# A change to a kernel

A Trainium2 kernel in raw Bass. Each change is traced through the code before it is run; then its result is given, and at the end why.

## The inputs

From the reference program:

~~~python
D_MODEL = 1024
BATCH = 1
SEQ = 512
DEPTH = 1
D_MIX = D_MODEL
D_A = D_MIX // 2
D_B = D_MIX - D_A
CHUNK = 128
H_A = 4
HD_A = D_A // H_A
H_B = 4
HD_B = D_B // H_B
CONV_W = 31
D_FF = 4 * D_MODEL
IN_COLS = 2 * D_A + 2 * D_B
EPS = 1e-6
HEAD_DIM = 64
DSA_HEADS = 8
DIFF_HEADS = 4
DIFF_DIM = 64
IDX_HEADS = 8
IDX_DIM = 64
TOPK_MAX = 256
D_FF_2 = 4 * D_MODEL
ROPE_THETA = 10000.0
Q_BLOCK = 128
NEG = -1e30
DSA_W = DSA_HEADS * HEAD_DIM
DIFF_W = DIFF_HEADS * 2 * DIFF_DIM
MIX_W = DSA_W + DIFF_W
IN_SIZES = (DSA_W, DSA_W, DSA_W,
            IDX_HEADS * IDX_DIM, IDX_DIM, IDX_HEADS,
            DIFF_W, DIFF_W, DIFF_W)
IN_COLS_2 = int(sum(IN_SIZES))
SPLIT_POINTS = tuple(int(v) for v in np.cumsum(IN_SIZES)[:-1])
f32 = jnp.float32
_drawn_inputs = setup_inputs
def setup_inputs(seed=0):
    out = dict(first_inputs(seed))
    for name, value in second_inputs(seed + 1).items():
        if name != "x":
            out[name + "_2"] = value
    return out
def setup_inputs(seed=0):
    import zlib
    import numpy as np
    out = dict(_drawn_inputs(seed))
    spreads = {}
    factors = {'sgu_ln_g': 9.54,
     'sgu_ln_b': 23.607,
     'conv_ln_b': 3.391,
     'g_post_mix_2': 3.989,
     'g_pre_mlp_2': 12.617,
     'g_post_mlp_2': 45.136,
     'g_diff_sub_2': 12.129,
     'lambda_q1_2': 43.528,
     'lambda_k1_2': 200.0,
     'lambda_q2_2': 2.781,
     'sgu_b': 3.059}
    for name, (base, spread) in spreads.items():
        noise = np.random.default_rng([zlib.crc32(name.encode()), seed]).standard_normal(out[name].shape)
        drawn = base * np.exp(spread * noise) if base else spread * noise
        out[name] = __import__('jax').numpy.asarray(drawn.astype(out[name].dtype))
    for name, factor in factors.items():
        out[name] = (out[name] * factor).astype(out[name].dtype)
    return out
~~~

## The kernel

This version passes the check below. Parts that the changes do not touch are left out, as marked.

~~~python
from contextlib import ExitStack
import math
import numpy as np
import concourse.bass as bass
from concourse import mybir
F32 = mybir.dt.float32
F32R = mybir.dt.float32r
ALU = mybir.AluOpType
ACT = mybir.ActivationFunctionType
P = 128
D = 1024
S = 512
KT = D // P
TB = S // P
FF = 4 * D
FT = FF // P
FH = FT // 2
TAPS = 31
PAD = TAPS - 1
HEADS = 8
HD = 64
TOPK = 128
DIFF_HEADS = 4
EPS = 1e-6
NEG = -1e30
TAKEN = -3e38
LAM_INIT = 0.8 - 0.6 * math.exp(0.0)
IDX_SCALE = (8 ** -0.5) * (64 ** -0.5)
ATT_SCALE = 64 ** -0.5
SLOTS = 4
POOL_TILES = 2
C_GLU = 0
C_V = C_GLU + 8
C_U = C_V + 4
C_OUT1 = C_U + 4
C_FF1 = C_OUT1 + 8
C_IDXK = C_FF1 + 4 * FH
C_QI = C_IDXK + 1
C_QD = C_QI + 4
C_KD = C_QD + 4
C_VD = C_KD + 4
C_VA = C_VD + 4
C_QA = C_VA + 4
C_KA = C_QA + 4
C_OUT2 = C_KA + 4
C_FF2 = C_OUT2 + 8
CHUNKS = C_FF2 + 4 * FH
E_V, E_U, E_OUT1 = 8, 12, 16
E_FF1 = E_OUT1 + 16
E_P2 = E_FF1 + 2 * FH
E_VD = E_P2 + 13
E_VA = E_VD + 4
E_QA = E_VA + 4
E_OUT2 = E_QA + 8
E_FF2 = E_OUT2 + 16
DIFF_TILES = DIFF_HEADS * TB
TILES = DIFF_TILES + HEADS * TB
FILL_FROM = 21
STEPS_AFTER = (2, 1, 2, 1, 2, 1, 1, 1)
def pieces_at(n):
    if n < FILL_FROM:
        return range(0)
    doubled = (24, 28, 32, 36)
    first = n - FILL_FROM + sum(d < n for d in doubled)
    return range(first, first + 1 + (n in doubled))
def tile_of(n):
    if n < DIFF_TILES:
        return True, n // TB, n % TB
    return False, (n - DIFF_TILES) // TB, n % TB
def score_tile(n):
    return 2 * n if n < DIFF_TILES else DIFF_TILES + n
COLS = {}
_at = 0
for _name, _n in (("norm1", 8), ("norm2", 8), ("final", 8), ("pre_mix", 8), ("post_mix", 8),
# ... lines 75 to 78 left out
NCOLS = _at
ROW_LNG, ROW_LNB, ROW_BS, ROW_LAM = 0, S, 2 * S, 3 * S
NROWS = 3 * S + 4 * HD
def build(nc, a):
    ctx = ExitStack()
    with ctx:
        place = [nc.sbuf_base + (-nc.sbuf_base) % 64]
        def size(shape):
            return 4 * int(np.prod(shape[1:]))
        def at(name, shape, dt, offset):
            return nc.alloc_sbuf_tensor_at(name, shape, dt, offset=offset)
        def sb(name, shape, dt=F32):
            offset = place[0]
            place[0] += size(shape) + (-size(shape)) % 32
            return at(name, shape, dt, offset)
        def sem(name):
            return ctx.enter_context(nc.semaphore(name))
        x = sb("x", [P, KT, S])
        xh = sb("xh", [P, KT, S], F32R)
# ... lines 98 to 113 left out
        ss = sb("ss", [P, S])
# ... lines 115 to 146 left out
        vd = at("vd", [P, TB, 512], F32, ul_at + 8192)
# ... lines 148 to 150 left out
        ym = at("ym", [P, KT, S], F32, uh_at + 8192)
# ... lines 152 to 161 left out
        kept = [tmb[0], tmb[1], rb, ss]
        assert behind + 16384 <= nc.sbuf_usable_end, (behind + 16384, nc.sbuf_usable_end)
        bank = [ctx.enter_context(nc.psum_tensor(f"bank{i}", [P, S], F32)) for i in range(8)]
        NB = bank[7]
# ... lines 166 to 169 left out
        high_ready, split_ready, chunk_done = sem("high_ready"), sem("split_ready"), sem("chunk_done")
# ... lines 171 to 174 left out
        xh_ready, xl_ready, sq_ready, sq_added = sem("xh_ready"), sem("xl_ready"), sem("sq_ready"), sem("sq_added")
        evacuated, down_out = sem("evacuated"), sem("down_out")
# ... lines 177 to 187 left out
        natural_done, even_out_done = sem("natural_done"), sem("even_out_done")
# ... lines 189 to 196 left out
        scores_done, shifted, exp_done, probs_ready, turned, pT_ready, pv_done, o_kept = (
            sem("scores_done"), sem("shifted"), sem("exp_done"), sem("probs_ready"), sem("turned"),
            sem("pT_ready"), sem("pv_done"), sem("o_kept"))
# ... lines 200 to 202 left out
        def col(name, k, n=1):
            return cols[:, COLS[name] + k:COLS[name] + k + n]
# ... lines 205 to 247 left out
            def high(c):
                nc.gpsimd.tensor_scalar(wh[c][:], raw[c][:], 1.0, 1.0, ALU.mult, ALU.mult).then_inc(high_ready, 1)
            def low(c):
                nc.gpsimd.tensor_tensor(wl[c][:], raw[c][:], wh[c][:].bitcast(F32), ALU.subtract
                                        ).then_inc(split_ready, 1)
# ... lines 253 to 260 left out
            def split_rounds(first, last):
                with pool.Fori(first, last) as i:
                    for c in range(SLOTS):
                        pool.wait_ge(raw_loaded[c], i * 16 + 16)
                        pool.wait_ge(chunk_done, i * SLOTS + (c - SLOTS + 1))
                        pool.sem_inc(slot_open, 1)
                        high(c)
                        pool.wait_ge(high_ready, i * SLOTS + (c + 1))
                        low(c)
            def split_chunk(n):
                pool.wait_ge(raw_loaded[n % SLOTS], 16 * (n // SLOTS + 1))
                pool.wait_ge(chunk_done, n - SLOTS + 1)
                high(n % SLOTS)
                pool.wait_ge(high_ready, n + 1)
                low(n % SLOTS)
            def glu(j):
                pool.wait_ge(sig_ready, j + 1)
                pool.wait_ge(glu_ready, j)
                nc.gpsimd.tensor_tensor(gpad[:, j, PAD:], gpad[:, j, PAD:], tmb[j][:], ALU.mult).then_inc(glu_ready, 1)
            def head_low(h):
                pool.wait_ge(mixb_high, h + 1)
                nc.gpsimd.tensor_tensor(ul[:, 4 + h], tmb[2 + h % 2][:], uh[:, 4 + h].bitcast(F32), ALU.subtract
                                        ).then_inc(mixb_low, 1)
            def v_shift():
                for t in range(TB):
                    pool.wait_ge(v_gained, t + 1)
                    nc.gpsimd.tensor_tensor(vg[:, t], vg[:, t], rows[:, ROW_LNB:ROW_LNB + S], ALU.add
                                            ).then_inc(v_done, 1)
# ... lines 289 to 311 left out
        def _(pe):
            mm = nc.tensor.matmul
            def three(out, wh_, wl_, mh, ml, start, stop):
                mm(out, wh_, mh, start=start, stop=False)
                mm(out, wh_, ml, start=False, stop=False)
                return mm(out, wl_, mh, start=False, stop=stop)
            def chunk_transposed(s, out, mh, ml, operand=None, tiles0=0, start=True, stop=True, halfway=None):
                for k in range(8):
                    if operand is not None:
                        pe.wait_ge(operand[0], operand[1] + k + 1)
                    ks = slice(k * P, k * P + P)
                    last = three(out, wh[s][:, ks], wl[s][:, ks], mh[:, tiles0 + k], ml[:, tiles0 + k],
                                 start and k == 0, stop and k == 7)
                    if k == 3 and halfway is not None:
                        halfway()
                last.then_inc(chunk_done, 1)
# ... lines 328 to 362 left out
            def norm_sums(i, src, which, ready, count, src2=None):
                if i >= 1:
                    pe.wait_ge(bc_used, i)
                pe.wait_ge(ready, count)
                for t in range(TB):
                    last = mm(NB[:, t:t + 1], src[:, t * P:t * P + P], inv[:, which:which + 1], start=True, stop=True)
                if src2 is not None:
                    for t in range(TB):
                        last = mm(NB[:, 4 + t:5 + t], src2[:, t * P:t * P + P], inv[:, which:which + 1],
                                  start=True, stop=True)
                last.then_inc(sums_done, 1)
            def norm_spread(i):
                pe.wait_ge(diag_ready, i + 1)
                mm(NB[:], ones[:], diag[:].rearrange("p a b -> p (a b)"), start=True, stop=True).then_inc(bc_done, 1)
            def conv_center(h):
                if h:
                    pe.wait_ge(cm_ready, h)
                pe.wait_ge(conv_step, (h + 1) * TAPS)
                mm(bank[4][:], center[:], conv_a[:, h % 2], start=True, stop=False)
                mm(bank[4][:], center[:], conv_o[:, h % 2], start=False, stop=True).then_inc(centered, 1)
            def mix_tokens(h):
                if h == 0:
                    pe.wait_ge(sguw_masked, 1)
                    pe.wait_ge(v_done, TB)
                if h >= 2:
                    pe.wait_ge(mix_used, h - 1)
                out = bank[5 + h % 2]
                for c in range(TB):
                    mm(out[:, c * P:c * P + P], vg[:, c, h * P:h * P + P], sguw[:, h], start=True, stop=False)
                    last = mm(out[:, c * P:c * P + P], ones[0:1, :], rows[0:1, ROW_BS + h * P:ROW_BS + h * P + P],
                              start=False, stop=True)
                last.then_inc(mixed, 1)
# ... lines 395 to 418 left out
            def out1(side, m, ks):
                n = C_OUT1 + 4 * side + m
                pe.wait_ge(split_ready, n + 1)
                for o in range(2):
                    out = 2 * m + o
                    b = (0, 1, 2, 3, 5, 6, 2, 3)[out] if side else out % 4
                    if ks[0] == 0 and side and m == 2:
                        pe.wait_ge(mix_used, 4)
                    elif ks[0] == 0:
                        pe.wait_ge(evacuated, E_OUT1 + (out + 5 if side else out - 3))
                    for k in ks:
                        pe.wait_ge((mixa_low, mixb_low)[side], k + 1)
                        ws = slice(k * 256 + o * P, k * 256 + o * P + P)
                        last = three(bank[b][:], wh[n % SLOTS][:, ws], wl[n % SLOTS][:, ws],
                                     uh[:, 4 * side + k], ul[:, 4 * side + k], k == 0, k == 3)
                if ks[-1] == 3:
                    last.then_inc(chunk_done, 1)
            for m in range(4):
                out1(0, m, range(4))
# ... lines 438 to 494 left out
            def project(n, u, operand=None):
                pe.wait_ge(split_ready, n + 1)
                pe.wait_ge(evacuated, E_P2 + u - 3)
                chunk_transposed(n % SLOTS, bank[u % 4][:], xh, xl, operand=operand)
            def logits(i0):
                for i in range(i0, i0 + 4):
                    tb, h = 1 + i // HEADS, i % HEADS
                    N = (tb + 1) * P
# ... lines 503 to 512 left out
                    mm(bank[4 + i % 4][:, 0:N], qi[r, h // 2, tb * P:tb * P + P], ki[r, 0:N],
                       start=True, stop=True).then_inc(logit_done, 1)
            project(C_IDXK, 0, operand=(xl_ready, 2 * KT))
            norm_sums(6, ss, 0, sq_added, 4 * KT, src2=ss2)
# ... lines 517 to 523 left out
            for t in range(TB):
                last = nc.tensor.transpose(bank[6][:, t * 32:t * 32 + 32], tmp[3][64:96, t * P:t * P + P],
                                           ident[64:96, 64:96])
            last.then_inc(wi_transposed, 1)
            project(C_QI + 3, 4)
            project(C_QD, 5)
# ... lines 530 to 535 left out
            def scores(n):
                diff, h, tb = tile_of(n)
                N = (tb + 1) * P
# ... lines 539 to 546 left out
                for g in ((2 * h, 2 * h + 1) if diff else (h,)):
# ... lines 548 to 551 left out
                    mm(bank[4 + i % 2][:, 0:N], q[r, g // 2, tb * P:tb * P + P], k[r, g // 2, 0:N],
                       start=True, stop=True).then_inc(scores_done, 1)
            def turn(n):
                diff, h, tb = tile_of(n)
                pe.wait_ge(probs_ready, n + 1)
                if n == DIFF_TILES:
                    pe.wait_ge(evacuated, E_OUT2)
                elif n:
                    pe.wait_ge(pT_ready, n if diff else n - 1)
                out = bank[3 if diff or n % 2 else 0]
                for j in range(tb + 1):
                    last = nc.tensor.transpose(out[:, j * P:j * P + P], probs[2 * (n % 3)][:, j * P:j * P + P], ident[:])
                last.then_inc(turned, 1)
            def values(n):
                diff, h, tb = tile_of(n)
                if diff:
                    out, v, cs = bank[6][:], vd, slice(h * P, h * P + P)
                    if tb == 0 and h:
                        pe.wait_ge(o_kept, h)
                else:
                    pair = h // 2
                    out = bank[(1, 6)[pair % 2]][64 * (h % 2):64 * (h % 2) + 64]
                    v, cs = va, slice(h * HD, h * HD + HD)
                    if tb == 0 and h == 2:
                        pe.wait_ge(o_kept, DIFF_HEADS)
                    elif tb == 0 and h % 2 == 0 and h:
                        pe.wait_ge(xl_ready, 3 * KT + 4 + pair - 1)
                pe.wait_ge(pT_ready, n + 1)
                for j in range(tb + 1):
                    last = mm(out[:, tb * P:tb * P + P], v[:, j, cs], pT[n % 2][:, j * P:j * P + P],
                              start=j == 0, stop=j == tb)
                last.then_inc(pv_done, 1)
            def out2_part(o, k, slot, out):
                pe.wait_ge(xl_ready, 3 * KT + (k + 4) % 8 + 1)
                ws = slice(k % 4 * 256 + o % 2 * P, k % 4 * 256 + o % 2 * P + P)
                return three(out[:], wh[slot][:, ws], wl[slot][:, ws], xh[:, k], xl[:, k], k % 4 == 0, k % 4 == 3)
            def out2_piece(piece):
                o, k = divmod(piece, 4)
                n = C_OUT2 + o // 2
                if k == 0:
# ... lines 592 to 595 left out
                    if o >= 2:
                        pe.wait_ge(evacuated, E_OUT2 + o - 1)
                last = out2_part(o, 4 + k, n % SLOTS, bank[(2, 7)[o % 2]])
                if k == 3:
                    last.then_inc(chunk_done if o % 2 else even_out_done, 1)
            def step(n):
                if n + 2 <= DIFF_TILES:
                    scores(n + 2)
                if DIFF_TILES < n + 3 < TILES:
                    scores(n + 3)
                for piece in pieces_at(n):
                    out2_piece(piece)
                if 0 <= n < TILES:
                    turn(n)
                if n >= 1:
                    values(n - 1)
                if n % 4 == 1 and 1 <= n // 4 <= DIFF_HEADS:
                    h = n // 4 - 1
                    norm_sums(8 + h, sq[h % 2], 1, head_sq, 5 + h)
                if n % 4 == 3 and 1 <= n // 4 <= DIFF_HEADS:
                    norm_spread(8 + n // 4 - 1)
            step(-2)
            step(-1)
            n = 0
            for c, steps in enumerate(STEPS_AFTER):
                pe.wait_ge(split_ready, C_QA + c + 1)
                pe.wait_ge(evacuated, E_QA + max(c - 2, 0))
                chunk_transposed((C_QA + c) % SLOTS, bank[c % 3][:], xh, xl)
                for _ in range(steps):
                    step(n)
                    n += 1
            for m in range(n, TILES + 1):
                step(m)
            def out2(m, ks):
                n = C_OUT2 + 4 + m
                pe.wait_ge(split_ready, n + 1)
                if m == 1 and ks[0] == 0:
                    pe.wait_ge(evacuated, E_OUT2 + 8)
                for o in (2 * m, 2 * m + 1):
                    if m >= 2:
                        pe.wait_ge(evacuated, E_OUT2 + 8 + o - 3)
                    for k in ks:
                        last = out2_part(o, k, n % SLOTS, bank[o % 4])
                if ks[-1] == 3:
                    last.then_inc(chunk_done, 1)
            out2(0, range(3))
            out2(1, range(3))
            out2(0, range(3, 4))
            out2(1, range(3, 4))
            out2(2, range(4))
            out2(3, range(4))
            norm_sums(12, ss, 0, sq_added, 5 * KT)
            norm_spread(12)
            feed_forward(C_FF2, E_FF2, 16, 4 * KT, 2 * FH, 13, 6 * KT, True)
            pe.wait_ge(bc_used, 14)
            pe.wait_ge(sq_added, 7 * KT - 1)
            pe.wait_ge(sq_ready, 7 * KT)
            for t in range(TB):
                ts = slice(t * P, t * P + P)
                mm(NB[:, t:t + 1], ss[:, ts], inv[:, 0:1], start=True, stop=False)
                last = mm(NB[:, t:t + 1], sq[1][:, ts], inv[:, 0:1], start=False, stop=True)
            last.then_inc(sums_done, 1)
            norm_spread(14)
        @block.scalar
        def _(act):
            A = nc.scalar.activation
            act.dma_start(cols[:], a["cols"]).then_inc(cols_loaded, 16)
            def norm_sd(i):
                act.wait_ge(sums_done, i + 1 if i < 7 else i)
                A(sd[:, 0:TB], NB[:, 0:TB], ACT.Sqrt, bias=eps[:]).then_inc(sd_ready, 1)
            def norm_rb(i, out, first=None):
                act.wait_ge(bc_done, i + 1)
                if first is not None:
                    act.wait_ge(*first)
                A(out[:], NB[:], ACT.Copy).then_inc(bc_used, 1)
            squares = [0]
            def square(src, scale=1.0):
                i = squares[0]
                if i >= 2:
                    act.wait_ge(sq_added, i - 1)
                A(sq[i % 2][:], src, ACT.Square, scale=scale).then_inc(sq_ready, 1)
                squares[0] += 1
            act.wait_ge(cols_loaded, 16)
            act.wait_ge(consts_ready, 11)
            for k in range(KT):
                act.wait_ge(x_loaded[k], 16)
                A(xh[:, k], x[:, k], ACT.Copy, scale=col("norm1", k)).then_inc(xh_ready, 1)
                square(x[:, k])
            act.dma_start(sguw[:], a["sguw"]).then_inc(sguw_loaded, 16)
# ... lines 685 to 687 left out
            def sigmoid(j):
                act.wait_ge(evacuated, 2 * j + 2)
                A(tmb[j][:], tmp[j][:], ACT.Sigmoid).then_inc(sig_ready, 1)
            def head_in(h):
                act.wait_ge(centered, h + 1)
                if h >= 2:
                    act.wait_ge(bc_used, h)
                    act.wait_ge(sums_done, h)
                A(cm[:, h % 2], bank[4][:], ACT.Copy).then_inc(cm_ready, 1)
                act.wait_ge(cm_ready, h + 1)
                if h < 2:
                    act.wait_ge(sq_added, KT)
                A(sq[h % 2][:], cm[:, h % 2], ACT.Square).then_inc(head_sq, 1)
            def head_out(h):
                act.wait_ge(bc_used, h + 2)
                if h >= 2:
                    act.wait_ge(mixb_low, h - 1)
                else:
                    act.wait_ge(glu_ready, h + 3)
                A(tmb[2 + h % 2][:], tmp[2 + h % 2][:], ACT.Silu, scale=col("conv_g", h), bias=col("conv_lb", h)
                  ).then_inc(silu_ready, 1)
                act.wait_ge(silu_ready, h + 1)
                A(uh[:, 4 + h], tmb[2 + h % 2][:], ACT.Copy).then_inc(mixb_high, 1)
            def u_gelu(j):
                act.wait_ge(evacuated, E_U + j + 1)
                A(ug[:, j], tmp[j % 2][:], ACT.Gelu).then_inc(u_ready, 1)
            def v_gelu(t):
                if t < 3:
                    act.wait_ge(natural_done, t + 1)
                else:
                    act.wait_ge(chunk_done, C_V + 4)
                A(vg[:, t], bank[t][:], ACT.Gelu, scale=rn1[:, t:t + 1]).then_inc(evacuated, 1)
            def a_high(h):
                act.wait_ge(mix_used, h + 1)
                A(uh[:, h], tmb[h % 2][:], ACT.Copy).then_inc(mixa_high, 1)
            sigmoid(0)
            sigmoid(1)
# ... lines 725 to 751 left out
            for k in range(KT):
                act.wait_ge(evacuated, E_OUT1 + 8 + k + 1)
                A(xh[:, k], x[:, k], ACT.Copy, scale=col("norm2", k)).then_inc(xh_ready, 1)
                if k == 0:
                    act.wait_ge(sums_done, 5)
# ... lines 757 to 761 left out
            def hidden(e0, u0):
                for h in range(2):
                    with act.Fori(0, FH // 4) as r:
                        for c in range(4):
                            act.wait_ge(evacuated, r * 4 + (e0 + h * FH + c + 1))
                            if u0 or h:
                                act.wait_ge(ul_ready, r * 4 + (u0 + h * FH + c - 3))
                            A(tmb[c][:], tmp[c][:], ACT.Square).then_inc(square_ready, 1)
                            A(uh[:, bass.ds(r * 4 + c, 1), :].rearrange("p a n -> p (a n)"), tmp[c][:], ACT.Square
                              ).then_inc(uh_ready, 1)
            hidden(E_FF1, 0)
            act.wait_ge(gain_ready, 1)
            for k in range(KT):
                act.wait_ge(down_out, 8 + k + 1)
                A(xh[:, k], x[:, k], ACT.Copy, scale=fgp[:, k:k + 1]).then_inc(xh_ready, 1)
                square(x[:, k])
                square(x[:, k], scale=col("final", k))
# ... lines 779 to 785 left out
            def move_rope(g, dst, m):
                act.wait_ge(rope_ready, g + 1)
                for hh in range(4):
                    for part in range(2):
                        p0 = 64 * (hh % 2) + 32 * part
                        act.dma_start(dst[p0:p0 + 32, 2 * m + hh // 2], ropey[32 * hh:32 * hh + 32, g % 2, part]
                                      ).then_inc(rope_moved[g % 2], 16)
# ... lines 793 to 796 left out
            act.wait_ge(wi_transposed, 1)
            A(wnat[:].rearrange("p a b -> p (a b)"), bank[6][:, 0:P], ACT.Copy).then_inc(wnat_ready, 1)
            move_rope(0, qi, 0)
            move_rope(1, qi, 1)
            def relu(i0):
                for i in range(i0, i0 + 4):
                    N = (2 + i // HEADS) * P
                    act.wait_ge(logit_done, i + 1)
                    if i >= 4:
                        act.wait_ge(score_step, i - 3)
                    else:
                        act.wait_ge(sq_added, 4 * KT)
                    A(relus[i % 4][:, 0:N], bank[4 + i % 4][:, 0:N], ACT.Relu).then_inc(relu_out, 1)
            def natural(dst, n0, before):
                for t in range(TB):
                    if t < 3:
                        act.wait_ge(natural_done, before + t + 1)
                    else:
                        act.wait_ge(chunk_done, n0 + 4)
                    A(dst[:, t], bank[(1 + t) % 4][:], ACT.Copy, scale=rn1[:, t:t + 1]).then_inc(evacuated, 1)
            relu(0)
            move_rope(2, qd, 0)
# ... lines 819 to 828 left out
            def exp(n):
                diff, h, tb = tile_of(n)
                N = (tb + 1) * P
                for e in range(2 if diff else 1):
                    slot = 2 * (n % 3) + e
                    act.wait_ge(shifted, score_tile(n) + e + 1)
                    A(probs[slot][:, 0:N], probs[slot][:, 0:N], ACT.Exp, scale=-1.0, bias=soft[:, slot:slot + 1],
                      accum_out=soft[:, 8 + slot:9 + slot]).then_inc(exp_done, 1)
            def keep_turned(n):
                diff, h, tb = tile_of(n)
                N = (tb + 1) * P
                act.wait_ge(turned, n + 1)
                if n >= 2:
                    act.wait_ge(pv_done, n - 1)
                else:
                    act.wait_ge(score_step, 24)
                A(pT[n % 2][:, 0:N], bank[3 if diff or n % 2 else 0][:, 0:N], ACT.Copy).then_inc(pT_ready, 1)
            def keep_output(h):
                act.wait_ge(pv_done, 4 * (h + 1))
                if h == 0:
                    act.wait_ge(ki_moved, 64)
                    act.wait_ge(rope_ready, 6)
                if h >= 2:
                    act.wait_ge(sums_done, 6 + h)
                A(kept[h][:], bank[6][:], ACT.Copy).then_inc(o_kept, 1)
                act.wait_ge(o_kept, h + 1)
                A(sq[h % 2][:], kept[h][:], ACT.Square).then_inc(head_sq, 1)
            def step(n):
                if 0 <= n < TILES:
                    keep_turned(n)
                if n + 2 < TILES:
                    exp(n + 2)
                for piece in pieces_at(n):
                    o, k = divmod(piece, 4)
                    if k == 3:
                        if o % 2:
                            act.wait_ge(chunk_done, C_OUT2 + o // 2 + 1)
                        else:
                            act.wait_ge(even_out_done, o // 2 + 1)
                        A(ym[:, o], bank[(2, 7)[o % 2]][:], ACT.Copy).then_inc(evacuated, 1)
                if n % 4 == 0 and 1 <= n // 4 <= DIFF_HEADS:
                    keep_output(n // 4 - 1)
                if n % 4 == 1 and 1 <= n // 4 <= DIFF_HEADS:
                    norm_sd(8 + n // 4 - 1)
                if DIFF_TILES + 2 <= n < DIFF_TILES + 6:
                    h = n - DIFF_TILES - 2
                    act.wait_ge(chunk_done, C_OUT2)
                    act.wait_ge(bc_used, 9 + h)
                    A(xh[:, 4 + h], kept[h][:], ACT.Copy).then_inc(xh_ready, 1)
                if n > DIFF_TILES and n % 8 == 0:
                    pair = (n - DIFF_TILES) // 8 - 1
                    act.wait_ge(pv_done, n)
                    A(xh[:, pair], bank[(1, 6)[pair % 2]][:], ACT.Copy).then_inc(xh_ready, 1)
            step(-2)
            step(-1)
            n = 0
            for c, steps in enumerate(STEPS_AFTER):
                for _ in range(steps):
                    step(n)
                    n += 1
                if c == 7:
                    step(n)
                    n += 1
                if c % 2:
                    if c == 5:
                        act.wait_ge(logit_done, 24)
                    move_rope(6 + c // 2, (qa, ka)[c // 4], c // 2 % 2)
            for m in range(n, TILES + 1):
                step(m)
            for k in range(KT):
                act.wait_ge(evacuated, E_OUT2 + 8 + k + 1)
                if k == 0:
                    act.wait_ge(sums_done, 11)
                square(ym[:, k])
                if k == KT - 1:
                    norm_sd(12)
                A(ym[:, k], ym[:, k], ACT.Copy, scale=col("post_mix", k)).then_inc(ym_gained, 1)
            norm_rb(12, rb, first=(y_scaled, 1))
            for k in range(KT):
                act.wait_ge(x4_step, k + 1)
                A(xh[:, k], x[:, k], ACT.Copy, scale=col("pre_mlp", k)).then_inc(xh_ready, 1)
                square(x[:, k])
            norm_sd(13)
            norm_rb(13, rb)
            hidden(E_FF2, 2 * FH)
            for k in range(KT):
                act.wait_ge(down_out, 24 + k + 1)
                square(y[:, k])
                if k < KT - 1:
                    A(y[:, k], y[:, k], ACT.Copy, scale=col("post_mlp", k)).then_inc(y_gained, 1)
            norm_sd(14)
            A(y[:, KT - 1], y[:, KT - 1], ACT.Copy, scale=col("post_mlp", KT - 1)).then_inc(y_gained, 1)
            norm_rb(14, rb, first=(result_step, 2))
        @block.vector
        def _(dve):
            V = nc.vector
            chain = [0]
            def link(ins):
                chain[0] += 1
                ins.then_inc(dve_chain, 1)
                dve.wait_ge(dve_chain, chain[0])
            def mul(out, p, q):
                return V.tensor_tensor(out, p, q, ALU.mult)
            squares = [0]
            lows = [0]
            def add_square(acc, first):
                i = squares[0]
                dve.wait_ge(sq_ready, i + 1)
                if first:
                    V.tensor_copy(acc[:], sq[i % 2][:]).then_inc(sq_added, 1)
                else:
                    dve.wait_ge(sq_added, i)
                    V.tensor_tensor(acc[:], acc[:], sq[i % 2][:], ALU.add).then_inc(sq_added, 1)
                squares[0] += 1
            def low_part(k, src, gain):
                dve.wait_ge(xh_ready, lows[0] + 1)
                V.scalar_tensor_tensor(out=xl[:, k], in0=src, scalar=gain, in1=xh[:, k].bitcast(F32),
                                       op0=ALU.mult, op1=ALU.subtract).then_inc(xl_ready, 1)
                lows[0] += 1
            def low_of(k, src):
                dve.wait_ge(xh_ready, lows[0] + 1)
                V.tensor_tensor(xl[:, k], src, xh[:, k].bitcast(F32), ALU.subtract).then_inc(xl_ready, 1)
                lows[0] += 1
            def spread(i, r):
                if i:
                    dve.wait_ge(bc_done, i)
                V.tensor_tensor(diag[:], ident[:].unsqueeze(1).to_broadcast([P, TB, P]),
                                r.unsqueeze(2).to_broadcast([P, TB, P]), ALU.mult).then_inc(diag_ready, 1)
            def norm_diag(i, keep=None):
                dve.wait_ge(sd_ready, i + 1)
                if i:
                    dve.wait_ge(diag_ready, i)
                link(V.reciprocal(rn[:, 0:TB], sd[:, 0:TB]))
                if keep is not None:
                    link(V.tensor_copy(keep[:], rn[:, 0:TB]))
                spread(i, rn[:, 0:TB])
# ... lines 965 to 971 left out
            def value(j):
                dve.wait_ge(chunk_done, C_GLU + 2 * j + 1)
                mul(gpad[:, j, PAD:], bank[(2 * j) % 4][:], rb[:]).then_inc(evacuated, 1)
            def gate(j):
                dve.wait_ge(chunk_done, C_GLU + 2 * j + 2)
                mul(tmp[j][:], bank[(2 * j + 1) % 4][:], rb[:]).then_inc(evacuated, 1)
            def glu(j):
                dve.wait_ge(sig_ready, j + 1)
                mul(gpad[:, j, PAD:], gpad[:, j, PAD:], tmb[j][:]).then_inc(glu_ready, 1)
            steps = [0]
            def conv(taps):
                for i in range(steps[0], steps[0] + taps):
                    j, t = divmod(i, TAPS)
                    if t == 0:
                        dve.wait_ge(glu_ready, j + 1)
                        if j >= 2:
                            dve.wait_ge(centered, j - 1)
                    acc = (conv_o if t % 2 else conv_a)[:, j % 2]
                    src = gpad[:, j, t:t + S]
                    w = col("conv_w", j * TAPS + t)
                    if t == 0:
                        ins = V.tensor_scalar(acc, src, w, col("conv_b", j), ALU.mult, ALU.add)
                    elif t == 1:
                        ins = V.tensor_scalar(acc, src, w, None, ALU.mult)
                    else:
                        dve.wait_ge(conv_step, i - 1)
                        ins = V.scalar_tensor_tensor(out=acc, in0=src, scalar=w, in1=acc, op0=ALU.mult, op1=ALU.add)
                    ins.then_inc(conv_step, 1)
                steps[0] += taps
            def u_scale(j):
                dve.wait_ge(chunk_done, C_U + j + 1)
                dve.wait_ge(evacuated, E_U)
                if j >= 2:
                    dve.wait_ge(u_ready, j - 1)
                else:
                    dve.wait_ge(sig_ready, 4)
                mul(tmp[j % 2][:], bank[j % 4][:], rb[:]).then_inc(evacuated, 1)
            def head_scale(h):
                dve.wait_ge(bc_done, h + 2)
                if h >= 2:
                    dve.wait_ge(silu_ready, h - 1)
                mul(tmp[2 + h % 2][:], cm[:, h % 2], NB[:]).then_inc(bc_used, 1)
            def head_low(h):
                dve.wait_ge(mixb_high, h + 1)
                dve.wait_ge(mixb_low, h)
                V.tensor_tensor(ul[:, 4 + h], tmb[2 + h % 2][:], uh[:, 4 + h].bitcast(F32), ALU.subtract
                                ).then_inc(mixb_low, 1)
            def v_moments(t):
                dve.wait_ge(evacuated, E_V + t + 1)
                link(V.bn_stats(stats[:, t, 0:6], vg[:, t]))
                V.bn_aggr(mvs[:, t, 0:2], stats[:, t, 0:6]).then_inc(v_stats, 1)
            def v_factors():
                dve.wait_ge(v_std, 1)
                link(V.reciprocal(mvs[:, :, 3:4], mvs[:, :, 2:3]))
                link(mul(mvs[:, :, 5:6], mvs[:, :, 0:1], mvs[:, :, 3:4]))
                V.tensor_scalar(mvs[:, :, 4:5], mvs[:, :, 5:6], -1.0, None, ALU.mult).then_inc(v_factor, 1)
            def v_gain(t):
                dve.wait_ge(v_normed, t + 1)
                mul(vg[:, t], vg[:, t], rows[:, ROW_LNG:ROW_LNG + S]).then_inc(v_gained, 1)
            def gated(h):
                dve.wait_ge(mixed, h + 1)
                dve.wait_ge(u_ready, h + 1)
                if h >= 2:
                    dve.wait_ge(mixa_low, h - 1)
                mul(tmb[h % 2][:], bank[5 + h % 2][:], ug[:, h]).then_inc(mix_used, 1)
            def gated_low(h):
                dve.wait_ge(mixa_high, h + 1)
                V.tensor_tensor(ul[:, h], tmb[h % 2][:], uh[:, h].bitcast(F32), ALU.subtract).then_inc(mixa_low, 1)
            def out1(k, side):
                dve.wait_ge(chunk_done, C_OUT1 + 4 * side + k // 2 + 1)
                if side:
                    dve.wait_ge(evacuated, E_OUT1 + KT)
                b = (0, 1, 2, 3, 5, 6, 2, 3)[k] if side else k % 4
                V.tensor_tensor(x[:, k], bank[b][:], x[:, k], ALU.add).then_inc(evacuated, 1)
            value(0)
            gate(0)
# ... lines 1048 to 1085 left out
            u_scale(3)
            conv(2)
            gated(0)
            gated(1)
            gated_low(0)
            gated(2)
            gated_low(1)
            gated(3)
            conv(1)
            gated_low(2)
            gated_low(3)
            rest = 4 * TAPS - steps[0]
            conv(rest - 16)
            out1(0, 0)
            out1(1, 0)
            norm_diag(3)
            conv(4)
            out1(2, 0)
            out1(3, 0)
            head_scale(2)
            conv(8)
            out1(4, 0)
            out1(5, 0)
            conv(4)
            out1(6, 0)
            out1(7, 0)
            norm_diag(4)
            head_scale(3)
            head_low(3)
            for k in range(0, KT, 2):
                for j in (k, k + 1):
                    out1(j, 1)
                for j in (k, k + 1):
                    low_part(j, x[:, j], col("norm2", j))
                    add_square(ss, j == 0)
            norm_diag(5)
            dve.wait_ge(bc_used, 6)
            def hidden(h, e0, u0, up0):
                with dve.Fori(0, FH // 4) as r:
                    for c in range(4):
                        dve.wait_ge(chunk_done, r * 4 + (up0 + c + 1))
                        if u0 or h:
                            dve.wait_ge(uh_ready, r * 4 + (u0 + h * FH + c - 3))
                        V.scalar_tensor_tensor(out=tmp[c][:], in0=bank[c][:], scalar=0.0, in1=rb[:], op0=ALU.max,
                                               op1=ALU.mult).then_inc(evacuated, 1)
                        dve.wait_ge(uh_ready, r * 4 + (u0 + h * FH + c + 1))
                        V.tensor_tensor(ul[:, bass.ds(r * 4 + c, 1), :].rearrange("p a n -> p (a n)"), tmb[c][:],
                                        uh[:, bass.ds(r * 4 + c, 1), :].rearrange("p a n -> p (a n)").bitcast(F32),
                                        ALU.subtract).then_inc(ul_ready, 1)
            def down_loop(dn0, acc, add, done0):
                with dve.Fori(0, 4) as r:
                    for o in range(2):
                        dve.wait_ge(chunk_done, r * 4 + (dn0 + 2 * o + 2))
                        dst = acc[:, bass.ds(r * 2 + o, 1), :].rearrange("p a n -> p (a n)")
                        if add:
                            V.tensor_tensor(dst, bank[4 + o][:], dst, ALU.add).then_inc(down_out, 1)
                        else:
                            V.tensor_copy(dst, bank[4 + o][:]).then_inc(down_out, 1)
            def down_tile(k, dn0, acc, done0):
                dve.wait_ge(chunk_done, dn0 + 2 * k + 2)
                dve.wait_ge(down_out, done0)
                V.tensor_tensor(acc[:, k], bank[4 + k % 2][:], acc[:, k], ALU.add).then_inc(down_out, 1)
            hidden(0, E_FF1, 0, C_FF1)
            down_loop(C_FF1 + FH, x, True, 0)
            hidden(1, E_FF1, 0, C_FF1 + 2 * FH)
            link(V.tensor_scalar(diff_gain[:], col("diff_g", 0), 1.0 - LAM_INIT, None, ALU.mult))
            mul(fgp[:], col("final", 0, 8), col("pre_mix", 0, 8)).then_inc(gain_ready, 1)
            dve.wait_ge(gain_ready, 1)
            for k in range(KT):
# ... lines 1155 to 1182 left out
            dve.wait_ge(lam_dots, 2)
            dve.wait_ge(chunk_done, C_IDXK + 1)
            b0 = bank[0]
            link(mul(tmp[0][0:32, :], b0[0:32, :], cosr[0:32, :]))
# ... lines 1187 to 1189 left out
            link(mul(tmp[1][0:32, :], b0[0:32, :], sinr[0:32, :]))
            V.tensor_tensor(tmb[1][0:32, :], tmp[0][0:32, :], tmp[1][0:32, :], ALU.add).then_inc(ki_ready, 1)
            V.scalar_tensor_tensor(out=tmp[3][64:96, :], in0=b0[64:96, :], scalar=IDX_SCALE, in1=rb[64:96, :],
                                   op0=ALU.mult, op1=ALU.mult).then_inc(evacuated, 1)
            def rope_first(g, n, first):
                dve.wait_ge(chunk_done, n + 1)
                if g:
                    dve.wait_ge(rope_ready, g)
                else:
                    dve.wait_ge(ki_ready, 1)
                mul(tmp[0][:], first[:], cosr[:]).then_inc(rope_step, 1)
                mul(tmb[3][:], first[:], sinr[:]).then_inc(evacuated, 1)
            def rope_second(g, n, second):
                dve.wait_ge(chunk_done, n + 2)
                mul(tmp[1][:], second[:], sinr[:]).then_inc(rope_step, 1)
                mul(tmp[2][:], second[:], cosr[:]).then_inc(evacuated, 1)
            def rope_join(g, out0):
                if g >= 2:
                    dve.wait_ge(rope_moved[g % 2], 128 * (g // 2))
                dve.wait_ge(rope_step, 3 * g + 2)
                V.tensor_tensor(ropey[:, g % 2, 0], tmp[0][:], tmp[1][:], ALU.subtract).then_inc(rope_step, 1)
                dve.wait_ge(evacuated, out0 + 2)
                dve.wait_ge(rope_step, 3 * g + 3)
                V.tensor_tensor(ropey[:, g % 2, 1], tmp[2][:], tmb[3][:], ALU.add).then_inc(rope_ready, 1)
            def early_rope(g):
                rope_first(g, C_QI + 2 * g, bank[(2 * g + 1) % 4])
                rope_second(g, C_QI + 2 * g, bank[(2 * g + 2) % 4])
                rope_join(g, E_P2 + 1 + 2 * g)
            def index_scores(i0):
                for i in range(i0, i0 + 4):
                    tb, h = 1 + i // HEADS, i % HEADS
                    N = (tb + 1) * P
# ... lines 1222 to 1235 left out
            def top(rounds):
                for _ in range(rounds):
                    for q in range(3):
                        N = (q + 2) * P
# ... lines 1240 to 1242 left out
                    for q in range(3):
                        N = (q + 2) * P
# ... lines 1245 to 1270 left out
            def shift(n):
                diff, h, tb = tile_of(n)
                N = (tb + 1) * P
# ... lines 1274 to 1283 left out
            def normalise(n):
                diff, h, tb = tile_of(n)
                N = (tb + 1) * P
# ... lines 1287 to 1291 left out
                if diff:
# ... lines 1293 to 1296 left out
                    V.scalar_tensor_tensor(out=p, in0=probs[slot + 1][:, 0:N], scalar=soft[:, f + 2:f + 3],
                                           in1=p, op0=ALU.mult, op1=ALU.add).then_inc(probs_ready, 1)
                else:
                    dve.wait_ge(exp_done, score_tile(n) + 1)
                    link(V.reciprocal(soft[:, f:f + 1], soft[:, 8 + slot:9 + slot]))
                    V.tensor_scalar(p, p, soft[:, f:f + 1], None, ALU.mult).then_inc(probs_ready, 1)
            def step(n):
                if 0 <= n < TILES:
                    normalise(n)
                if n + 2 < TILES:
                    shift(n + 2)
                if n % 4 == 2 and 1 <= n // 4 <= DIFF_HEADS:
                    norm_diag(8 + n // 4 - 1)
                if n % 4 == 0 and 2 <= n // 4 <= DIFF_HEADS + 1:
                    h = n // 4 - 2
                    dve.wait_ge(bc_done, 9 + h)
                    V.scalar_tensor_tensor(out=kept[h][:], in0=kept[h][:], scalar=diff_gain[:], in1=NB[:],
                                           op0=ALU.mult, op1=ALU.mult).then_inc(bc_used, 1)
                if DIFF_TILES + 3 <= n < DIFF_TILES + 7:
                    h = n - DIFF_TILES - 3
                    dve.wait_ge(bc_used, 9 + h)
                    low_of(4 + h, kept[h][:])
                if n > DIFF_TILES + 8 and n % 8 == 1:
                    pair = (n - DIFF_TILES) // 8 - 1
                    low_of(pair, bank[(1, 6)[pair % 2]][:])
            step(-2)
            step(-1)
            n = 0
            for c, steps in enumerate(STEPS_AFTER):
                for _ in range(steps):
                    step(n)
                    n += 1
                g = 6 + c // 2
                if c % 2:
                    rope_second(g, C_QA + c - 1, bank[c % 3])
                    if c == 7:
                        step(n)
                        n += 1
                    rope_join(g, E_QA + c - 1)
                else:
                    rope_first(g, C_QA + c, bank[c % 3])
                    top(1)
                if c == 6:
                    dve.wait_ge(top_step, marks[0])
                    for tb in range(1, TB):
                        N = (tb + 1) * P
                        V.tensor_scalar(work[:, tb, 0:N], work[:, tb, 0:N], TAKEN / 2, NEG, ALU.is_gt, ALU.mult
                                        ).then_inc(top_step, 1)
                    dve.wait_ge(top_step, marks[0] + 3)
            for m in range(n, TILES + 1):
                step(m)
            low_of(3, bank[6][:])
            dve.wait_ge(evacuated, E_OUT2 + 8)
            for k in range(KT):
                dve.wait_ge(chunk_done, C_OUT2 + 4 + k // 2 + 1)
                V.tensor_tensor(ym[:, k], bank[k % 4][:], ym[:, k], ALU.add).then_inc(evacuated, 1)
                if k:
                    add_square(ss, k == 1)
            add_square(ss, False)
            norm_diag(12)
            dve.wait_ge(bc_done, 13)
            dve.wait_ge(ym_gained, 1)
            mul(ym[:, 0], ym[:, 0], NB[:]).then_inc(y_scaled, 1)
            for k in range(KT):
                dve.wait_ge(y_scaled, k + 1)
                V.tensor_tensor(x[:, k], x[:, k], ym[:, k], ALU.add).then_inc(x4_step, 1)
                if k:
                    low_part(k - 1, x[:, k - 1], col("pre_mlp", k - 1))
                    add_square(ss, k == 1)
            dve.wait_ge(x4_step, KT)
            low_part(KT - 1, x[:, KT - 1], col("pre_mlp", KT - 1))
# ... lines 1368 to 1380 left out
            for k in range(0, KT - POOL_TILES, 2):
# ... lines 1382 to 1385 left out
                for j in (k, k + 1):
                    dve.wait_ge(result_step, k + j + 1)
                    V.tensor_tensor(x[:, j], x[:, j], y[:, j], ALU.add).then_inc(result_step, 1)
def kernel(**inputs):
    import concourse.bacc as bacc
# ... lines 1391 to 1393 left out
    def columns(v):
        return np.reshape(v, (-1, P)).T
    def tiles(w, n):
        k, m = w.shape
        return w.reshape(k // P, P, m // n, n).transpose(2, 1, 0, 3).reshape(m // n, P, -1)
    def natural(w):
        return w.reshape(4, 2, P, 512).transpose(0, 2, 1, 3).reshape(4, P, 1024)
    def halves(w):
        return w.reshape(D, 2, 4, 2, 32).transpose(0, 1, 3, 2, 4).reshape(D, 512)
    def down(w):
        return w.reshape(2, 2, 8, P, 8, P).transpose(0, 4, 1, 3, 2, 5).reshape(2, 16, P, 1024)
    def feed_forward(w_up, w_down):
        up, dn = tiles(w_up, P).reshape(2, FH, P, 1024), down(w_down)
        return [up[0], dn[0], up[1], dn[1]]
# ... lines 1408 to 1427 left out
    arrays = {
# ... lines 1429 to 1433 left out
        "cos": np.tile(np.cos(angle), (4, 1)),
        "sin": np.tile(np.sin(angle), (4, 1)),
# ... lines 1436 to 1439 left out
    a = {n: nc.dram_tensor(n, v.shape, mybir.dt.from_np(v.dtype), kind="ExternalInput").ap()
         for n, v in arrays.items()}
    a["out"] = nc.dram_tensor("out", (KT, P, S), F32, kind="ExternalOutput").ap()
# ... lines 1443 to 1446 left out
~~~

## The check

Each version is built for the chip and then run in the instruction-level simulator with its race detector on. The run must end, and the outputs must be finite and agree with the reference within bounds. A version can fail by a data race, a semaphore race, a deadlock, NaN or inf, wrong values, a read of memory that it has not written, or a refusal by the build. The simulator fills memory that was never written with NaN and refuses most reads of bytes that still belong to an earlier tile.

## Change 1, to the kernel above

~~~diff
--- before.py
+++ after.py
@@ -56,6 +56,7 @@
 DIFF_TILES = DIFF_HEADS * TB
 TILES = DIFF_TILES + HEADS * TB
 FILL_FROM = 21
+OUT2_BANKS = (0, 6, 2, 3)
 STEPS_AFTER = (2, 1, 2, 1, 2, 1, 1, 1)
 def pieces_at(n):
     if n < FILL_FROM:
@@ -565,15 +566,17 @@
             def values(n):
                 diff, h, tb = tile_of(n)
                 if diff:
-                    out, v, cs = bank[6][:], vd, slice(h * P, h * P + P)
-                    if tb == 0 and h:
+                    out, v, cs = bank[1 if h == 3 else 6][:], vd, slice(h * P, h * P + P)
+                    if tb == 0 and h == 3:
+                        pe.wait_ge(evacuated, E_OUT2)
+                    elif tb == 0 and h:
                         pe.wait_ge(o_kept, h)
                 else:
                     pair = h // 2
-                    out = bank[(1, 6)[pair % 2]][64 * (h % 2):64 * (h % 2) + 64]
+                    out = bank[(6, 1)[pair % 2]][64 * (h % 2):64 * (h % 2) + 64]
                     v, cs = va, slice(h * HD, h * HD + HD)
-                    if tb == 0 and h == 2:
-                        pe.wait_ge(o_kept, DIFF_HEADS)
+                    if tb == 0 and h in (0, 2):
+                        pe.wait_ge(o_kept, 3 if h == 0 else 4)
                     elif tb == 0 and h % 2 == 0 and h:
                         pe.wait_ge(xl_ready, 3 * KT + 4 + pair - 1)
                 pe.wait_ge(pT_ready, n + 1)
@@ -629,15 +632,17 @@
             def out2(m, ks):
                 n = C_OUT2 + 4 + m
                 pe.wait_ge(split_ready, n + 1)
+                if m == 0 and ks[0] == 0:
+                    pe.wait_ge(xl_ready, 3 * KT + 4 + 3)
                 if m == 1 and ks[0] == 0:
                     pe.wait_ge(evacuated, E_OUT2 + 8)
                 for o in (2 * m, 2 * m + 1):
                     if m >= 2:
                         pe.wait_ge(evacuated, E_OUT2 + 8 + o - 3)
                     for k in ks:
-                        last = out2_part(o, k, n % SLOTS, bank[o % 4])
-                if ks[-1] == 3:
-                    last.then_inc(chunk_done, 1)
+                        last = out2_part(o, k, n % SLOTS, bank[OUT2_BANKS[o % 4]])
+                    if ks[-1] == 3:
+                        last.then_inc(chunk_done if o % 2 else even_out_done, 1)
             out2(0, range(3))
             out2(1, range(3))
             out2(0, range(3, 4))
@@ -850,7 +855,7 @@
                     act.wait_ge(rope_ready, 6)
                 if h >= 2:
                     act.wait_ge(sums_done, 6 + h)
-                A(kept[h][:], bank[6][:], ACT.Copy).then_inc(o_kept, 1)
+                A(kept[h][:], bank[1 if h == 3 else 6][:], ACT.Copy).then_inc(o_kept, 1)
                 act.wait_ge(o_kept, h + 1)
                 A(sq[h % 2][:], kept[h][:], ACT.Square).then_inc(head_sq, 1)
             def step(n):
@@ -878,7 +883,7 @@
                 if n > DIFF_TILES and n % 8 == 0:
                     pair = (n - DIFF_TILES) // 8 - 1
                     act.wait_ge(pv_done, n)
-                    A(xh[:, pair], bank[(1, 6)[pair % 2]][:], ACT.Copy).then_inc(xh_ready, 1)
+                    A(xh[:, pair], bank[(6, 1)[pair % 2]][:], ACT.Copy).then_inc(xh_ready, 1)
             step(-2)
             step(-1)
             n = 0
@@ -1098,26 +1103,39 @@
             conv(rest - 16)
             out1(0, 0)
             out1(1, 0)
+            conv(5)
             norm_diag(3)
             conv(4)
             out1(2, 0)
             out1(3, 0)
             head_scale(2)
-            conv(8)
+            conv(5)
             out1(4, 0)
             out1(5, 0)
-            conv(4)
+            conv(2)
             out1(6, 0)
             out1(7, 0)
             norm_diag(4)
             head_scale(3)
             head_low(3)
-            for k in range(0, KT, 2):
-                for j in (k, k + 1):
-                    out1(j, 1)
-                for j in (k, k + 1):
-                    low_part(j, x[:, j], col("norm2", j))
-                    add_square(ss, j == 0)
+            def x1_low(k):
+                low_part(k, x[:, k], col("norm2", k))
+            for k in range(4):
+                out1(k, 1)
+            x1_low(0)
+            x1_low(1)
+            add_square(ss, True)
+            out1(4, 1)
+            out1(5, 1)
+            add_square(ss, False)
+            for k in range(2, 6):
+                x1_low(k)
+                add_square(ss, False)
+            out1(6, 1)
+            out1(7, 1)
+            for k in (6, 7):
+                x1_low(k)
+                add_square(ss, False)
             norm_diag(5)
             dve.wait_ge(bc_used, 6)
             def hidden(h, e0, u0, up0):
@@ -1318,7 +1336,7 @@
                     low_of(4 + h, kept[h][:])
                 if n > DIFF_TILES + 8 and n % 8 == 1:
                     pair = (n - DIFF_TILES) // 8 - 1
-                    low_of(pair, bank[(1, 6)[pair % 2]][:])
+                    low_of(pair, bank[(6, 1)[pair % 2]][:])
             step(-2)
             step(-1)
             n = 0
@@ -1345,11 +1363,14 @@
                     dve.wait_ge(top_step, marks[0] + 3)
             for m in range(n, TILES + 1):
                 step(m)
-            low_of(3, bank[6][:])
+            low_of(3, bank[1][:])
             dve.wait_ge(evacuated, E_OUT2 + 8)
             for k in range(KT):
-                dve.wait_ge(chunk_done, C_OUT2 + 4 + k // 2 + 1)
-                V.tensor_tensor(ym[:, k], bank[k % 4][:], ym[:, k], ALU.add).then_inc(evacuated, 1)
+                if k % 2:
+                    dve.wait_ge(chunk_done, C_OUT2 + 4 + k // 2 + 1)
+                else:
+                    dve.wait_ge(even_out_done, 4 + k // 2 + 1)
+                V.tensor_tensor(ym[:, k], bank[OUT2_BANKS[k % 4]][:], ym[:, k], ALU.add).then_inc(evacuated, 1)
                 if k:
                     add_square(ss, k == 1)
             add_square(ss, False)
~~~

### Trace

1. Hunks in order:
 - New constant `OUT2_BANKS = (0, 6, 2, 3)`.
 - PE `values`: diff head 3 moves from bank 6 to bank 1. Attention pairs swap to `(6, 1)`. The waits on `evacuated` and `o_kept` at tb 0 are redistributed.
 - PE `out2`: a new `xl_ready` wait, banks through `OUT2_BANKS`, and one increment per output, alternating `even_out_done` and `chunk_done`.
 - ACT `keep_output` and its pair copy follow the bank swap.
 - DVE: conv taps are resplit around side-0 `out1`. The side-1 loop of `out1`, `low_part` and `add_square` is reordered.
 - DVE `low_of` follows the bank swap. The final `ym` loop waits on `even_out_done` for even k.

2. Is bank 1 free for diff head 3? Its tiles are n = 12..15, written by PE in steps 13..16. The earlier users of bank 1 in this phase are the QA chunks with `c % 3 == 1`, c = 1, 4, 7. `STEPS_AFTER` sums to 11, so all eight chunks are issued before step 11. Their reads increment `evacuated` up to E_QA + 8 = E_OUT2, which is the value in `pe.wait_ge(evacuated, E_OUT2)`. DVE reaches that increment in `rope_second` at c = 7, ahead of its step 10, so PE step 13 gets it without a cycle. `turn` writes banks 3 and 0, `scores` 4 and 5, and the pieces 2 and 7, so nothing else writes bank 1.

3. Reader of head 3: ACT step 16 calls `keep_output(3)`, waits `pv_done` 16, and reads `bank[1 if h == 3 else 6]`. That count comes with `values(15)` in PE step 16. Head 2 stays in bank 6, read by `keep_output(2)` at ACT step 12 after `pv_done` 12. PE no longer waits `o_kept` 3 at tile 12, but tile 12 no longer touches bank 6. The pT slots keep their own `pv_done` and `pT_ready` waits.

4. Could pair 0 overwrite head 2 in bank 6? Tile 16 has h = 0, tb = 0, bank 6, and now waits `o_kept` 3, the copy of head 2. Pair 1 starts at h = 2 in bank 1 and waits `o_kept` 4, the copy of head 3. Pair 2 (h = 4, bank 6) waits `xl_ready` 3*KT + 5. The low parts are 4 for the diff heads at DVE n = 19..22, then pair 0 at n = 25, so that count means pair 0 was read by both engines, since `low_of` waits `xh_ready` first. Pair 3 (h = 6, bank 1) waits 3*KT + 6, pair 1's low. Each `start` clears the written quadrants only, and head halves sit on partitions 0..63 and 64..127.

5. Bank expressions of the readers: ACT copies at n = 24, 32, 40, 48 use 6, 1, 6, 1. DVE uses 6, 1, 6 at n = 25, 33, 41, and then `low_of(3, bank[1][:])`. They agree with PE.

6. `out2`, m = 0: o = 0 writes bank 0 and o = 1 writes bank 6. Bank 6 last held pair 2, whose low part is number 3*KT + 7, and the new wait asks for exactly that. It can be met: DVE issues it at n = 41, needing ACT's n = 40 copy after `pv_done` 40, all before PE finishes its steps. Bank 0 last held `turn(46)`. `values(47)` waited `pT_ready` 48, so that copy is past. Bank 1, still holding pair 3, is not in `OUT2_BANKS`.

7. m = 1: o = 2, 3 use banks 2 and 3. Bank 2's piece is released by `evacuated` E_OUT2 + 8, and bank 3's `turn(47)` by `pT_ready` 48. m = 2: o = 4 waits +9, the DVE read of k = 0 in bank 0; o = 5 waits +10, the read of k = 1 in bank 6. o = 6 and o = 7 wait +11 and +12 for banks 2 and 3. Reuse distance stays four.

8. Do the increments still count? The pieces number 28 steps plus 4 doubled = 32, so o = 0..7 give four `even_out_done` and four `chunk_done`. Then `out2(0, range(3))` and `out2(1, range(3))` increment nothing. `out2(0, range(3, 4))` gives `even_out_done` 5 at o = 0 and one `chunk_done` at o = 1. DVE waits `4 + k // 2 + 1`: 5, 6, 7, 8 for k = 0, 2, 4, 6. Odd k wait `C_OUT2 + 4 + k // 2 + 1`, as chunk numbering requires. `chunk_done`, which also frees the weight slot, still follows the slot's last use. The Trainium skill's TensorE page states that MATMULs complete in program order, so the even signal cannot stand for an unfinished group. Part of `out2_piece` is left out; its printed increment line is enough for this count.

9. An early read of bank 0 by DVE runs beside PE writes into bank 6. The skill's PSUM page makes a collision a matter of one bank and quadrant, so these separate banks do not meet. `ym[:, k]` in the sum was written by ACT, covered by `dve.wait_ge(evacuated, E_OUT2 + 8)`.

10. Who next writes bank 1 after `low_of(3)`? `out2_part` with k = 3 waits `xl_ready` 3*KT + 8, which is that read, and every `out2` last part passes through it on PE. The body of `feed_forward` is left out but is issued later on PE. Bank 1 is therefore free.

11. Conv taps: formerly 4 + 8 + 4 = 16 after `rest - 16`; now 5 + 4 + 5 + 2 = 16. From step 108 the values are 113, 117, 122, 124. All lie in head 3 (93..123), so no `t == 0` wait moves. Each tap waits `conv_step` i - 1, the previous update of its own accumulator. Step 124 is still issued before `out1(6, 0)` and `norm_diag(4)`, so `conv_center(3)` gets its count no later than before. The extra taps ahead of `norm_diag(3)` need no result of it.

12. Side-1 loop: the `out1` order remains 0..7, so `evacuated` numbers still name the same k. PE's out = 6 waits +11 and out = 7 waits +12, the reads of banks 2 and 3 by k = 2, 3, issued early. Outs 0..3 need only side-0 evacuations, so DVE's first four calls do not depend on its low parts. Outs 4 and 5 need `mix_used` 4, long reached.

13. Could ACT and DVE lock over `sq`? ACT's printed loop gives `xh[k]`; lines after it are partly unseen, with the square presumably there. Its `square` number i waits `sq_added` i - 1, two back. `x1_low(1)` needs xh[1], after square 0 at most. `x1_low(2)` needs square 1 at most. Before `x1_low(3)` adds 0..2 are issued; before `x1_low(4)`, adds 0..3. Square k - 1 needs only add k - 3, so no cycle. Adds total 1 + 1 + 4 + 2 = 8, with only the first a copy into `ss`; the rest wait `sq_added` i. Low parts run 0..7, matching `lows` and `xh_ready`. `norm_diag(5)` comes after all of them.

14. Weighing: no fault found. The riskiest access is the o = 1 write of `out2` into bank 6 over pair 2, closed by `pe.wait_ge(xl_ready, 3 * KT + 4 + 3)`. The next riskiest is head 3 in bank 1, closed by the `evacuated` E_OUT2 wait. Numerically only placement changes, not arithmetic. The forecast is a pass, with some doubt left to the unseen PE order around side-1 `out1`.

Verdict before the run: it passes the check (chance of passing: 89 in 100).

### Result

The version passed the check.

## Why change 1 passed

A near version failed with a data race:

~~~text
PsumBankConflict: PSUM bank conflict (core 0): Activation READ(bank1) and the earlier PE WRITE(bank1) both use PSUM bank 1, partitions 0-31, and nothing orders them: the earlier instruction is PE instruction #3354 and engine Activation is only synchronized with PE instructions through #3336.
Prior Instruction I-3692 :  PE Matmult out=[dt.float32@bank1_set:[[512, 128], [1, 512]]] in=[dt.float32r@xh_50_set+1024:[[4096, 128], [1, 512]], dt.float32r@wl1_61_set+640:[[1024, 128], [1, 128]]] start_tensor_calc=False stop_tensor_calc=False tile_size=(128, 128) tile_position=(0, 0) 
[cut]
~~~

From that version to this one:

~~~diff
--- before.py
+++ after.py
@@ -57,4 +57,5 @@
 TILES = DIFF_TILES + HEADS * TB
 FILL_FROM = 21
+OUT2_BANKS = (0, 6, 2, 3)
 STEPS_AFTER = (2, 1, 2, 1, 2, 1, 1, 1)
 def pieces_at(n):
@@ -632,4 +633,6 @@
                 n = C_OUT2 + 4 + m
                 pe.wait_ge(split_ready, n + 1)
+                if m == 0 and ks[0] == 0:
+                    pe.wait_ge(xl_ready, 3 * KT + 4 + 3)
                 if m == 1 and ks[0] == 0:
                     pe.wait_ge(evacuated, E_OUT2 + 8)
@@ -638,5 +641,5 @@
                         pe.wait_ge(evacuated, E_OUT2 + 8 + o - 3)
                     for k in ks:
-                        last = out2_part(o, k, n % SLOTS, bank[o % 4])
+                        last = out2_part(o, k, n % SLOTS, bank[OUT2_BANKS[o % 4]])
                     if ks[-1] == 3:
                         last.then_inc(chunk_done if o % 2 else even_out_done, 1)
@@ -1368,5 +1371,5 @@
                 else:
                     dve.wait_ge(even_out_done, 4 + k // 2 + 1)
-                V.tensor_tensor(ym[:, k], bank[k % 4][:], ym[:, k], ALU.add).then_inc(evacuated, 1)
+                V.tensor_tensor(ym[:, k], bank[OUT2_BANKS[k % 4]][:], ym[:, k], ALU.add).then_inc(evacuated, 1)
                 if k:
                     add_square(ss, k == 1)
~~~

The easiest place to break is the start of `out2`, when attention pair 3 still lies in bank 1 until ACT's step 48 copy and DVE's `low_of(3, bank[1][:])`. `OUT2_BANKS = (0, 6, 2, 3)` keeps o = 0..3 out of bank 1. o = 1 goes to bank 6, whose pair 2 was read by the low part that raises `xl_ready` to 3*KT + 7.

The near version used `bank[o % 4]`, so o = 1 wrote bank 1. The message's PE write has moving operand `xh_50_set+1024` (k = 2) and weights `wl1_61_set+640`, which is 2 * 256 + 128, hence o = 1, k = 2. That part waits only for 3*KT + 7, while pair 3's low part is 3*KT + 8. The ACT read is likely the pair-3 copy, ordered only behind `pv_done` 48, before that matmul.

The added `xl_ready` wait is not what separates the two: o = 0 at k = 2 already waits the same count before o = 1 begins. In the kernel before the change pair 2 was in bank 1 and pair 3 in bank 6, so the same wait protected `bank[o % 4]`.

The rule, unordered engines must not share a bank and quadrant, comes from the message and from the Trainium skill's PSUM page.

On a chip. No chip run of this version is shown, and a pass in the simulator leaves that open.

The trace in hindsight. The forecast was right. Step 6 decided it: bank 6 is released at 3*KT + 7, and bank 1 "is not in `OUT2_BANKS`". Step 2 is false in "ahead of its step 10": at c = 7 DVE runs `step(10)` first, then `rope_second`, then `step(11)`; the wait for E_OUT2 is still met. Step 14 credits the new wait for bank 6, but `out2_part` for o = 0 at k = 2 already asks for 3*KT + 7. Step 13 guessed the unseen squares, and step 10 leaned on the unseen `feed_forward`; the pass settles both doubts for the simulator, as it does the order around side-1 `out1`.

To carry over. When PSUM accumulators swap banks, find which bank holds the last result to be evacuated, and check that the next phase's first matmuls, issued before that evacuation is waited for, use other banks.
